# A change to a kernel

A Trainium2 kernel in raw Bass. Each change is traced through the code before it is run; then its result is given, and at the end why.

## The inputs

From the reference program:

~~~python
D_MODEL = 1024
BATCH = 1
SEQ = 1024
DEPTH = 2
GRID_W = 64
CTX_LEN = 256
EPS = 1e-6
Q_BLOCK = 128
ROPE_THETA = 10000.0
F32 = jnp.float32
POOL_WINDOWS = (2, 4, 8, 16)
POOL_GROUP = D_MODEL // 8
POOL_WIDTH = POOL_GROUP * len(POOL_WINDOWS)
DIFF_HEADS = 4
DIFF_HEAD_DIM = 64
DIFF_V_DIM = 2 * DIFF_HEAD_DIM
DIFF_QK_WIDTH = DIFF_HEADS * 2 * DIFF_HEAD_DIM
DIFF_WIDTH = DIFF_HEADS * DIFF_V_DIM
AB_IN_WIDTH = POOL_WIDTH + 2 * DIFF_QK_WIDTH + DIFF_WIDTH
AB_OUT_WIDTH = POOL_WIDTH + DIFF_WIDTH
MLA_HEADS = 16
MLA_NOPE = 64
MLA_ROPE = 32
MLA_QK = MLA_NOPE + MLA_ROPE
MLA_V = 64
MLA_Q_RANK = 384
MLA_KV_RANK = 256
FFN_HIDDEN = -(-(8 * D_MODEL) // (3 * 256)) * 256
N_AB = (DEPTH + 1) // 2
N_MLA = DEPTH // 2
kernel_name = "hybrid_pool_diffattn_mla_prefix_dit"
~~~

The reference program's inputs, by name, type and shape:

~~~text
x: float32 [1, 1024, 1024]
c: float32 [1, 1024]
ctx: float32 [1, 256, 1024]
c_ctx: float32 [1024]
mod_w: float32 [2, 1024, 6144]
mod_b: float32 [2, 6144]
norm_mix_g: float32 [2, 1024]
norm_ffn_g: float32 [2, 1024]
ffn_w_gate: float32 [2, 1024, 2816]
ffn_w_up: float32 [2, 1024, 2816]
ffn_w_down: float32 [2, 2816, 1024]
ab_w_in: float32 [1, 1024, 2048]
ab_w_out: float32 [1, 1024, 1024]
pool_w: float32 [1, 4, 128, 128]
pool_scale: float32 [1, 512]
diff_q_norm_g: float32 [1, 64]
diff_k_norm_g: float32 [1, 64]
diff_lam_q1: float32 [1, 64]
diff_lam_k1: float32 [1, 64]
diff_lam_q2: float32 [1, 64]
diff_lam_k2: float32 [1, 64]
diff_subln_g: float32 [1, 128]
mla_w_dq: float32 [1, 1024, 384]
mla_q_lat_g: float32 [1, 384]
mla_w_uq: float32 [1, 384, 1536]
mla_w_dkv: float32 [1, 1024, 288]
mla_kv_lat_g: float32 [1, 256]
mla_w_ukv: float32 [1, 256, 2048]
mla_q_norm_g: float32 [1, 96]
mla_k_norm_g: float32 [1, 96]
mla_w_out: float32 [1, 1024, 1024]
~~~

## The kernel

This version passes the check below. Parts that the changes do not touch are left out, as marked.

~~~python
from contextlib import ExitStack
import numpy as np
import concourse.bass as bass
from concourse import mybir
F32 = mybir.dt.float32
F32R = mybir.dt.float32r
ALU = mybir.AluOpType
ACT = mybir.ActivationFunctionType
AX = mybir.AxisListType
D = 1024
KT = D // 128
LAT, CTX = 1024, 256
T = LAT + CTX
# ... lines 14 to 16 left out
HEADS0, HD0 = 4, 64
# ... lines 18 to 28 left out
RANGES = ((0, LAT, 0), (LAT, T, 1))
TT = T // 128
# ... lines 31 to 33 left out
    at = 0
# ... lines 35 to 75 left out
    return eng.Fori(0, n)
def load_block(e, sp, p, i, j, src):
    sp.wait_ge(e.split_done, p.number(i, j) + 1)
    s = p.slots[j]
    sp.dma_start(e.raw[:, s, 0:src.shape[1]], src).then_inc(e.raw_full[s], 16)
def settle_pool(e):
    e.nc.gpsimd.tensor_tensor(e.spare[:, 0:1], e.ident[:, 0:1], e.ident[:, 0:1], ALU.mult)
def split_block(e, pool, p, i, j, n):
    nc, s, num = e.nc, p.slots[j], p.number(i, j)
    pool.wait_ge(e.raw_full[s], p.filled(i, j))
    pool.wait_ge(e.w_used, num + 1)
    settle_pool(e)
    nc.gpsimd.tensor_scalar(e.whi[:, s, 0:n], e.raw[:, s, 0:n], 1.0, 1.0, ALU.mult, ALU.mult).then_inc(e.split_hi, 1)
    pool.wait_ge(e.split_hi, num + 1)
    nc.gpsimd.tensor_tensor(e.wlo[:, s, 0:n], e.raw[:, s, 0:n], e.whi[:, s, 0:n].bitcast(F32),
                            ALU.subtract).then_inc(e.split_done, 1)
def block_ready(e, pe, p, i, j):
    pe.wait_ge(e.split_done, p.number(i, j) + 1 + RING)
def block_used(e, eng, p, i, j):
    eng.wait_ge(e.w_used, p.number(i, j) + 1 + RING)
def free_at_start(eng, counts):
    for s, n in counts:
        eng.sem_inc(s, n)
def products(nc, out, pairs):
    n = 3 * len(pairs)
    at = 0
    for sh, sl, mh, ml in pairs:
        for a, b in ((sh, mh), (sh, ml), (sl, mh)):
            last = nc.tensor.matmul(out, a, b, start=at == 0, stop=at == n - 1)
            at += 1
    return last
def weight_pairs(e, s, m, acts, kt=KT):
    w = lambda buf, k: buf[:, s, k * m:(k + 1) * m]
# ... lines 109 to 115 stand in the diff
        sb, sem = e.phase(ctx)
        mx, nb = sb("a0_max", [128, 4, 2, 2], F32), sb("a0_negmax", [128, 4, 2], F32)
        s0, s1 = sb("a0_sum0", [128, 2, 10], F32), sb("a0_sum1", [128, 2], F32)
# ... lines 119 to 125 stand in the diff
            return 8 * (n // 10) + min(n % 10, 8)
        def scores_in(n):
            h, q = divmod(n, 10)
            if n >= N:
                return None
            if n == 0 or 1 <= q < 8:
                return n
            return n + 2 if q == 8 and h + 1 < HEADS0 else None
        def unit(J, k):
            return first_unit[J] + k if 0 <= J < PAIR_COUNT and k < len(PAIRS0[J % 5]) else None
        def pair_of(u):
            J = max(y for y in range(PAIR_COUNT) if first_unit[y] <= u)
            return J, u - first_unit[J]
        def work_in(n):
            if n % 2:
                J = (n - 3) // 2
                a = [("u", unit(J - 1, 4)), ("v", unit(J - 1, 3))]
                b = [("u", unit(J, 0)), ("v", unit(J - 1, 4)), ("u", unit(J, 1))]
            else:
                J = (n - 4) // 2
                a = [("u", unit(J, 2)), ("v", unit(J, 0))]
                b = [("u", unit(J, 3)), ("v", unit(J, 1)), ("v", unit(J, 2))]
            return [[x for x in y if x[1] is not None] for y in (a, b)]
        SUMS_AT = [10 * h + 17 for h in range(HEADS0 - 1)] + [N + 2]
        SCALES_AT = [[min(10 * h + x, N + 1) for x in (19, 20, 21, 22, 23)] for h in range(HEADS0 - 1)] + [[N + 3] * 5]
        def extras_in(n):
            return ([("s", h) for h in range(HEADS0) if SUMS_AT[h] == n]
                    + [("b", h, p) for h in range(HEADS0) for p in range(5) if SCALES_AT[h][p] == n])
        def turns_of(work):
            return [x for x in work if x[0] == "u"]
        def outs_of(work):
            return [pair_of(x[1])[0] for x in work if x[0] == "v" and x[1] + 1 == first_unit[pair_of(x[1])[0] + 1]]
        turn_order = [x for n in range(PERIODS) for y in (*work_in(n), extras_in(n)) for x in y if x[0] != "v"]
        turn_index = {x: i for i, x in enumerate(turn_order)}
# ... lines 160 to 165 left out
        with nc.Block() as block:
            @block.sync
            def _(sp):
                def values(h):
                    if h >= 2:
                        sp.wait_ge(s["pv"], 21 * (h - 1))
                    sp.dma_start(vs[:, h % 2, :, :].rearrange("p t v -> p (t v)"), S["v0"][h, :, :]).then_inc(s[f"v{h % 2}"], 16)
                values(0)
                for h in range(1, HEADS0):
# ... lines 175 to 192 left out
            def _(pe):
# ... lines 194 to 196 left out
                        pe.wait_ge(e.pre_q, 64)
                    else:
                        pe.wait_ge(s[f"qk{h % 2}"], 192 * ((h + h % 2) // 2))
                def context(n):
                    h, q = divmod(n, 10)
                    if n:
                        pe.wait_ge(s["e0"], n)
                        pe.wait_ge(s["e1"], n)
                    for m in range(2):
                        for x in range(2):
                            last = nc.tensor.matmul(e.ps[:, CB + m * CTX:CB + (m + 1) * CTX], qs[h % 2][:, m, q * 128:(q + 1) * 128],
                                                    ks[h % 2][:, m, x, LAT:T], start=x == 0, stop=x == 1)
                    last.then_inc(s["ctx"], 1)
                def latent(n, m):
                    h, q = divmod(n, 10)
                    if n:
                        pe.wait_ge(s[f"e{m}"], n if q else n - 2)
                    for a in (0, BANK):
                        for x in range(2):
                            last = nc.tensor.matmul(e.ps[:, (M0, M1)[m] + a:(M0, M1)[m] + a + BANK],
                                                    qs[h % 2][:, m, q * 128:(q + 1) * 128], ks[h % 2][:, m, x, a:a + BANK],
                                                    start=x == 0, stop=x == 1)
                    last.then_inc(s[f"lat{m}"], 1)
                def bank_free(x):
                    if turn_index[x] < 2:
                        return
                    y = turn_order[turn_index[x] - 2]
                    if y[0] == "u":
                        pe.wait_ge(s["copy"], y[1] + 1)
                    elif y[0] == "s":
                        pe.wait_ge(s["vv"], y[1] + 1)
                    else:
                        pe.wait_ge(s["tmp"], 5 * y[1] + y[2] + 1)
# ... lines 230 to 237 stand in the diff
                            at = tbank(("u", u)) + x * 256 + y * 128
                            last = nc.tensor.transpose(e.ps[:, at:at + 128], P[:, (2 * J + y) % RING_P, key * 128:(key + 1) * 128],
                                                       e.ident[:])
                    last.then_inc(s["turn"], 1)
                def value(u):
                    J, k = pair_of(u)
                    h = J // 5
# ... lines 245 to 250 stand in the diff
                    for x, key in enumerate(PAIRS0[J % 5][k]):
                        last = nc.tensor.matmul(e.ps[:, OB:OB + 256], vs[:, h % 2, key, :], pt[:, u % PT, x * 256:x * 256 + 256],
                                                start=k == 0 and x == 0, stop=k == len(PAIRS0[J % 5]) - 1 and x == 1)
                    last.then_inc(s["pv"], 1)
                def extra(x):
                    bank_free(x)
                    if x[0] == "s":
                        h = x[1]
                        pe.wait_ge(s["sq"], 5 * h + 5)
                        for q in range(10):
                            last = nc.tensor.matmul(e.ps[:, tbank(x) + q:tbank(x) + q + 1], sq[:, h % 2, q * 128:(q + 1) * 128], e.sel[:, 2:3],
                                                    start=True, stop=True)
                    else:
                        _, h, p = x
                        pe.wait_ge(s["rd"], h + 1)
                        for y, q in enumerate(tiles(h, p)):
                            last = nc.tensor.transpose(e.ps[:, tbank(x) + y * 128:tbank(x) + (y + 1) * 128],
                                                       rd[:, q:q + 1].broadcast_to([128, 128]), e.ident[:])
                    last.then_inc(s["turn"], 1)
                def units(work):
                    for kind, u in work:
                        (turn if kind == "u" else value)(u)
                for n in range(PERIODS):
                    a, b = work_in(n)
                    t = scores_in(n)
                    if t is not None:
                        if t % 10 == 0:
                            arrived(t // 10)
                        latent(t, 0)
                    units(a)
                    if n < N:
                        context(n)
                    if t is not None:
                        latent(t, 1)
                    units(b)
                    for x in extras_in(n):
                        extra(x)
            @block.scalar
            def _(act):
                def exps(n, m):
                    h, q = divmod(n, 10)
                    a = 0 if q < 8 else LAT
                    if m == 0:
                        if n >= RING_P:
                            act.wait_ge(s["turn"], last_turn(n - RING_P) + 1)
                        act.wait_ge(s["n0"], n + 1)
                        src, dst = e.ps[:, M0 + a:M0 + T], P[:, n % RING_P, a:T]
# ... lines 298 to 305 stand in the diff
                        total = s1[:, n % 2:n % 2 + 1]
                    nc.scalar.activation(dst, src, ACT.Exp, bias=nb[:, n % 4, m:m + 1], accum_out=total).then_inc(s[f"e{m}"], 1)
                def copy(x):
                    u = x[1]
                    if u == 0:
                        for y in range(4):
                            act.wait_ge(e.ustored[y], 48)
                    act.wait_ge(s["turn"], turn_index[x] + 1)
                    if u >= PT:
                        act.wait_ge(s["pv"], u - PT + 1)
                    nc.scalar.activation(pt[:, u % PT, :], e.ps[:, tbank(x):tbank(x) + BANK], ACT.Copy).then_inc(s["copy"], 1)
                def copy_out(J):
                    h, p = divmod(J, 5)
                    act.wait_ge(s["pv"], first_unit[J + 1])
                    if h >= 2:
                        act.wait_ge(s["tmp"], 5 * (h - 2) + p + 1)
                    nc.scalar.activation(o_sb[:, h % 2, 256 * p:256 * p + 256], e.ps[:, OB:OB + 256], ACT.Copy).then_inc(s["out"], 1)
                def normed(h, p):
                    x = 5 * h + p
                    act.wait_ge(s["tmp"], x + 1)
                    nc.scalar.activation(ahi[:, h, 256 * p:256 * p + 256], tmp[:, x % 2, :], ACT.Copy).then_inc(s["nhi"], 1)
                for n in range(PERIODS):
                    a, b = work_in(n)
                    for x in turns_of(a):
                        copy(x)
                    for J in outs_of(a):
                        copy_out(J)
                    if n < N:
                        exps(n, 0)
                    for x in turns_of(b)[:1]:
                        copy(x)
                    for J in outs_of(b):
                        copy_out(J)
                    if n < N:
                        exps(n, 1)
                    for x in turns_of(b)[1:]:
                        copy(x)
                    for x in extras_in(n - 1):
                        if x[0] == "s":
                            act.wait_ge(s["vv"], x[1] + 1)
                            nc.scalar.activation(sd[:], vv[:], ACT.Sqrt).then_inc(s["sd"], 1)
                    for x in extras_in(n):
                        if x[0] == "b":
                            normed(*x[1:3])
            @block.vector
            def _(dve):
                def top(n, m):
                    dve.wait_ge(s[f"lat{m}"], latents_before(n) + 1)
                    nc.vector.tensor_reduce(mx[:, n % 4, m, 0:1], e.ps[:, (M0, M1)[m]:(M0, M1)[m] + LAT], AX.X, ALU.max)\
                      .then_inc(s[f"top{m}"], 1)
                def context_top(n):
                    dve.wait_ge(s["ctx"], n + 1)
                    src = e.ps[:, CB:CB + 2 * CTX].rearrange("p (m k) -> p m k", m=2)
                    if n % 10 < 8:
                        nc.vector.tensor_reduce(mx[:, n % 4, :, 1], src, AX.X, ALU.max).then_inc(s["topc"], 1)
                    else:
                        nc.vector.tensor_reduce(nb[:, n % 4, :], src, AX.X, ALU.max, negate=True).then_inc(s["n0"], 1)
                def negative(n, m):
                    dve.wait_ge(s[f"top{m}"], latents_before(n) + 1)
                    dve.wait_ge(s["topc"], latents_before(n) + 1)
                    nc.vector.tensor_reduce(nb[:, n % 4, m:m + 1], mx[:, n % 4, m, :], AX.X, ALU.max, negate=True).then_inc(s[f"n{m}"], 1)
                def factor(n):
                    x = n % 2
                    dve.wait_ge(s["e0"], n + 1)
                    dve.wait_ge(s["e1"], n + 1)
# ... lines 371 to 392 stand in the diff
                        h = x[1]
                        nc.vector.scalar_tensor_tensor(ev[:], s0[:, h % 2, :], EPS, s0[:, h % 2, :], ALU.mult, ALU.mult).then_inc(s["ev"], 1)
                        dve.wait_ge(s["ev"], h + 1)
                        nc.vector.scalar_tensor_tensor(vv[:], e.ps[:, tbank(x):tbank(x) + 10], 1.0 / VD0, ev[:], ALU.mult, ALU.add)\
                          .then_inc(s["vv"], 1)
                        return
                    _, h, p = x
                    y = 5 * h + p
                    if y >= 2:
                        dve.wait_ge(s["nhi"], y - 1)
                        dve.wait_ge(s["nlo"], y - 1)
                    nc.vector.scalar_tensor_tensor(tmp[:, y % 2, :], o_sb[:, h % 2, 256 * p:256 * p + 256], e.subln[:, 0:1],
                                                   e.ps[:, tbank(x):tbank(x) + 256], ALU.mult, ALU.mult).then_inc(s["tmp"], 1)
                for n in range(PERIODS):
                    t = scores_in(n)
                    if t is not None:
                        top(t, 0)
                    if n < N:
                        context_top(n)
                        if n % 10 < 8:
                            negative(n, 0)
                            if n and n % 10 == 0:
                                negative(n, 1)
                    if 1 <= n <= N:
                        factor(n - 1)
                    if t is not None:
                        top(t, 1)
                        if t == n:
                            negative(n, 1)
                    if 1 <= n <= N:
                        join(n - 1)
                    for J in (*outs_of(work_in(n - 1)[1]), *outs_of(work_in(n)[0])):
                        square(J)
                    for x in extras_in(n - 1):
                        if x[0] == "s":
                            dve.wait_ge(s["sd"], x[1] + 1)
                            if x[1]:
                                dve.wait_ge(s["turn"], turn_index["b", x[1] - 1, 4] + 1)
                            nc.vector.reciprocal(rd[:], sd[:]).then_inc(s["rd"], 1)
                    for x in extras_in(n):
# ... lines 433 to 454 stand in the diff
                            nc.gpsimd.memset(pooled[0][:, 0:3, a:b], 0.0).then_inc(e.pool_zero, 1)
                        split_block(e, pool, mixp, 0, 0, 1024)
                    for x in extras_in(n):
                        if x[0] == "b":
                            normed_low(*x[1:3])
POOL_SEGS = ((PAD, 0, LAT), (3 * PAD + LAT, LAT, CTX))
POOL_W = LAT + CTX + 4 * PAD
POOL_PADS = ((0, PAD), (PAD + LAT, 3 * PAD + LAT), (POOL_W - PAD, POOL_W))
def load_pooled(e, sp, u, g):
    for at, a, n in POOL_SEGS:
        sp.dma_start(u[:, g, at:at + n], e.scratch["u0"][g, :, a:a + n]).then_inc(e.pool_in[g], 16)
def pool_mixer(e, ahi, alo, residual, x_dram, pooled, parts, weights):
    nc = e.nc
    W, G = POOL_W, len(WINDOWS)
    u, pw, edge = pooled
    minus, scaled = weights
    with ExitStack() as ctx:
        sb, sem = e.phase(ctx)
        s = {x: sem("pm_" + x) for x in ("zero", "minus", "scaled", "sum", "src", "y", "hi", "lo", "x")}
        def moved(a):
            return PAD + a if a < LAT else 3 * PAD + a
        def final(g):
            return parts[2 * (g % 2) + (WINDOWS[g] // 2).bit_length() % 2]
        with nc.Block() as block:
            @block.sync
            def _(sp):
                load_pooled(e, sp, u, G - 1)
                for k in range(KT):
                    sp.dma_start(residual[:, k, :], x_dram[k, :, :]).then_inc(s["x"], 16)
                e.clear_old(sp)
                sp.wait_ge(s["x"], 16 * KT)
            @block.gpsimd
            def _(pool):
# ... lines 488 to 560 left out
def heads1(e, cqh, cql, ckh, ckl, krt, ssb, spare):
    nc, S = e.nc, e.scratch
    KQ, KK = Q_RANK // 128, KV_RANK // 128
    NQ = HEADS1 * QK1
# ... lines 565 to 569 left out
        at, taken = taken, taken + n
        ap = spare[:, at:at + n]
        return ap if len(shape) == 1 else ap.rearrange("p (a b) -> p a b", b=shape[1])
    sq, ra, rb = view(NQ), view(HEADS1, ROPE), view(HEADS1, ROPE)
# ... lines 574 to 577 left out
    at = (TT + 1) * ROPE
    krot = e.squares[:, at:at + TT * ROPE].rearrange("p (t f) -> p t f", f=ROPE)
    with ExitStack() as ctx:
# ... lines 581 to 586 left out
        at = e.ahead_at + 16 * NQ
# ... lines 588 to 594 left out
        s = {x: sem("h1_" + x) for x in (
            "cons", "whi", "wlo", "tab", "pre", "sw", "rc", "prep", "unitq", "unitk", "unitv", "sqq", "sqk", "ssq", "ssk",
            "sdq", "sdk", "rq", "rk", "rkr", "qs", "ks", "ra", "qrot", "kr", "turn", "hi", "lo", "vhi", "vlo")}
# ... lines 598 to 622 left out
        with nc.Block() as block:
# ... lines 624 to 663 left out
            def _(pool):
# ... lines 665 to 691 left out
                def rope_k(t):
                    x = kn[:, t % 4, :].rearrange("p (h d) -> p h d", d=QK1)
                    pool.wait_ge(s["rkr"], t + 1)
                    if t >= 4:
                        pool.wait_ge(s["turn"], 16 * (t // 2) - 16)
# ... lines 697 to 704 left out
            def _(pe):
# ... lines 706 to 732 left out
                def turn(t, u):
# ... lines 734 to 752 left out
                    last.then_inc(s["turn"], 1)
                for t in range(TT + 2):
                    for n in range(3):
                        if t < QT:
                            query(t, n)
                        turn(t, n)
                    for n in range(2):
                        if t < TT:
                            key(t, n)
                        turn(t, 3 + n)
                    if t < TT:
                        value(t, 0)
                    turn(t, 5)
                    turn(t, 6)
                    if t < TT:
                        value(t, 1)
                    turn(t, 7)
            @block.scalar
            def _(act):
# ... lines 772 to 774 left out
                def high(t, u):
# ... lines 776 to 779 left out
                    act.wait_ge(s["turn"], n + 1)
# ... lines 781 to 784 left out
                def square_q(t):
# ... lines 786 to 788 left out
                    nc.scalar.activation(sq[:, 0:NQ], e.ps[:, QB:QB + NQ], ACT.Square).then_inc(s["sqq"], 1)
                def square_k(t):
# ... lines 791 to 795 left out
                    nc.scalar.activation(sq[:, 0:2 * BANK], e.ps[:, KB:KB + 2 * BANK], ACT.Square).then_inc(s["sqk"], 1)
# ... lines 797 to 836 left out
            def _(dve):
# ... lines 838 to 849 left out
                def sum_q(t, half):
# ... lines 851 to 854 left out
                    nc.vector.tensor_reduce(ssq[:, 8 * half:8 * half + 8],
                                            sq[:, half * NQ // 2:(half + 1) * NQ // 2].rearrange("p (h d) -> p h d", d=QK1),
                                            AX.X, ALU.add).then_inc(s["ssq"], 1)
                def sum_k(t):
# ... lines 859 to 861 left out
                    nc.vector.tensor_reduce(ssk, sq[:, 0:2 * BANK].rearrange("p (h d) -> p h d", d=NOPE), AX.X, ALU.add)\
                      .then_inc(s["ssk"], 1)
                def scale_q(t, half):
                    if half == 0:
# ... lines 866 to 870 left out
                        if t >= 4:
                            dve.wait_ge(s["turn"], 16 * (t // 2) - 24)
# ... lines 873 to 877 left out
                def scale_k(t):
# ... lines 879 to 885 left out
                    if t >= 4:
                        dve.wait_ge(s["turn"], 16 * (t // 2) - 16)
# ... lines 888 to 900 left out
                nc.vector.tensor_tensor(krb_sq(krt, sq), krt, krt, ALU.mult).then_inc(s["pre"], 1)
# ... lines 902 to 905 left out
                nc.vector.tensor_reduce(ssr, krb_sq(krt, sq), AX.X, ALU.add).then_inc(s["pre"], 1)
# ... lines 907 to 939 left out
def attention1(e, oh, ol, residual, mixp, w_out, ring_at):
    nc, S = e.nc, e.scratch
    with ExitStack() as ctx:
        sb, sem = e.phase(ctx)
        qs = nc.alloc_sbuf_tensor_at("a1_q", [128, 2, 2, LAT], F32R, offset=ring_at)
        ks = nc.alloc_sbuf_tensor_at("a1_k", [128, 2, 2, T], F32R, offset=ring_at + 16 * LAT)
# ... lines 946 to 948 left out
        raw, rec, whole = sb("a1_raw", [128, LAT], F32), sb("a1_recip", [64, LAT], F32), sb("a1_whole", [128, LAT], F32)
        top, neg = sb("a1_top", [128, QT, 3], F32), sb("a1_negmax", [128, QT], F32R)
        ident = sb("a1_ident", [128, 128], F32R)
        s = {x: sem("a1_" + x) for x in ("early", "unit", "zero", "qk0", "qk1", "v0", "v1", "rows", "aux", "auxr", "neg", "st", "exp", "pl",
                                         "pv", "raw", "rec", "whole", "ohi", "out", "x")}
        OB, XB = 4 * BANK, 6 * BANK
# ... lines 955 to 969 left out
        with nc.Block() as block:
            @block.sync
            def _(sp):
                free_at_start(sp, [(s["qk0"], 32), (s["auxr"], 2), (s["exp"], 8), (s["pv"], 2), (s["raw"], 1),
                                   (s["whole"], 1), (s["ohi"], 1), (s["out"], 1), (s["neg"], 1)])
                def load(h, par, first):
# ... lines 976 to 985 left out
                    if not first:
                        sp.wait_ge(s["pv"], h * KS - KS + 2)
# ... lines 988 to 1004 left out
            def _(pe):
                def aux(g, par, u, first=False):
                    bank = XB + (u % 2) * BANK
                    if first:
                        bank = (XB, XB + BANK, OB, OB + BANK)[u % 4]
# ... lines 1010 to 1031 left out
                    else:
                        for x in range(2):
                            q = unit(u)[0] + x
                            last = nc.tensor.matmul(e.ps[:, bank + x * CTX:bank + (x + 1) * CTX],
                                                    qs[0:QK1, par, 0, q * 128:(q + 1) * 128],
                                                    ks[0:QK1, par, 0, LAT:T], start=True, stop=True)
# ... lines 1038 to 1047 left out
                def value(h, par, kk, x):
# ... lines 1049 to 1055 left out
                    o = OB + a
# ... lines 1057 to 1059 left out
                    if x == 1:
                        last.then_inc(s["pv"], 1)
# ... lines 1062 to 1084 left out
            def _(dve):
                def read_aux(g, par, u, first=False):
                    bank = (XB, XB + BANK, OB, OB + BANK)[u % 4] if first else XB + (u % 2) * BANK
# ... lines 1088 to 1096 left out
                    else:
                        nc.vector.tensor_reduce(top[:, q:q + 2, c], e.ps[:, bank:bank + BANK].rearrange("p (q k) -> p q k", k=CTX),
# ... lines 1099 to 1114 left out
                def recip(g, x):
# ... lines 1116 to 1118 left out
                    nc.vector.reciprocal(rec[:, x * 128:(x + 1) * 128], raw[64:128, x * 128:(x + 1) * 128]).then_inc(s["rec"], 1)
                def divide(g, par):
                    dve.wait_ge(s["rec"], g * QT + QT)
                    dve.wait_ge(s["out"], g + 1)
                    nc.vector.tensor_tensor(whole[64 * par:64 * par + 64, :], raw[0:64, :], rec[:, :],
# ... lines 1124 to 1138 left out
            def _(act):
                def step(h, par, tiles, kk, more):
                    k = h * KS + kk
                    for x in range(2):
                        act.wait_ge(s["st"], k * 2 + x + 1)
                        if x == 0:
                            act.wait_ge(s["pv"], k + 1)
# ... lines 1146 to 1153 left out
                def copy_out(g):
                    act.wait_ge(s["pv"], g * KS + KS + 2)
                    act.wait_ge(s["whole"], g + 1)
                    nc.scalar.activation(raw[:, :], e.ps[:, OB:OB + LAT], ACT.Copy).then_inc(s["raw"], 1)
# ... lines 1158 to 1185 left out
def krb_sq(krt, sq):
    return sq[:, 0:TT * ROPE].rearrange("p (t f) -> p t f", f=ROPE)
# ... lines 1188 to 1194 left out
def mixer_ffn(e, name, stream, h, hi, lo, n_tok, w_out, w_ffn, layer, hidden, latents=None, out=None, mixp=None, split=0):
# ... lines 1196 to 1209 left out
    jobs = [(P, m, c) for P, cs in enumerate(passes) for m in range(KT) for c in cs]
# ... lines 1211 to 1214 left out
    with ExitStack() as ctx:
# ... lines 1216 to 1221 left out
        if latents:
            sq, tmp = sb(f"{name}_sq", [128, 2, BANK], F32), sb(f"{name}_tmp", [128, 3, BANK], F32)
# ... lines 1224 to 1227 left out
        else:
# ... lines 1229 to 1233 left out
            sq, junk = whole[:, 2, 4:6, :], whole[:, 3, 4:6, :].rearrange(flat)
# ... lines 1235 to 1240 left out
        cond2 = total[:, 0:1024], (sq[:].rearrange(flat) if latents else None)
        own, rest = (24, 32) if layer == 0 else (72, 80)
        rms, rstd = sb(f"{name}_rms", [128, TT], F32), sb(f"{name}_rstd", [128, TT], F32)
        s = {x: sem(f"{name}_{x}") for x in ("chunk", "res", "sq", "add", "sum", "rms", "rstd", "bc", "tmp", "nhi", "nwhole",
# ... lines 1245 to 1250 left out
        if latents:
            e.ahead = nc.alloc_sbuf_tensor_at("h1_qn", [128, 4, NQ1], F32, offset=e.ahead_at)
            t = {x: sem(f"{name}_t_{x}") for x in ("sq", "acc", "sum", "rms", "rstd", "bc", "tmp", "nhi", "nwhole", "lo0", "lo1",
                                                   "chunk", "lsq", "hi", "lo", "kr", "add", "lsum", "turn", "krt", "ss", "spill")}
# ... lines 1255 to 1262 left out
        else:
# ... lines 1264 to 1268 left out
            def slot(pos):
# ... lines 1270 to 1286 left out
        def mixed(eng, J):
            P, m, c = jobs[J]
            if c == passes[P][-1]:
                block_used(e, eng, mixp, 0, P * KT + m)
# ... lines 1291 to 1303 left out
        for m in range(0, KT, 2):
            uses += [[(x, a, w, 0)] for x in (m, m + 1) for a, w in chunks[:2]]
            if n == 3:
                uses.append([(m, LAT, CTX, 0), (m + 1, LAT, CTX, CTX)])
        NB = len(uses)
        if latents:
            last_uses = [[(m, a, w, 0)] for a, w in chunks[:2] for m in range(KT)]
            last_uses += [[(m, LAT, CTX, 0), (m + 1, LAT, CTX, CTX)] for m in range(0, KT, 2)]
# ... lines 1312 to 1317 left out
        with nc.Block() as block:
# ... lines 1319 to 1381 left out
            def _(pool):
# ... lines 1383 to 1414 left out
                def half(i, old, pos, of):
                    free(i, old, pos)
                    settle(pos)
                    nc.gpsimd.tensor_scalar(wh[:, slot(pos), :], of, 1.0, 1.0, ALU.mult, ALU.mult).then_inc(s["half_hi"], 1)
                    pool.wait_ge(s["half_hi"], i * HALVES + pos + 1)
                    nc.gpsimd.tensor_tensor(wl[:, slot(pos), :], of, wh[:, slot(pos), :].bitcast(F32), ALU.subtract).then_inc(s["half"], 1)
                def combine(i, x, dst, a, b, op):
                    nc.gpsimd.tensor_tensor(dst, a, b, op).then_inc(s["wsum"], 1)
                    pool.wait_ge(s["wsum"], i * 8 + x + 1)
# ... lines 1424 to 1427 left out
                def pair(i, old, j, at, x0, between):
# ... lines 1429 to 1435 left out
                    combine(i, x0, spare[:, :], a11, a21, ALU.subtract)
                    combine(i, x0 + 1, a21, a21, a22, ALU.add)
                    pool.wait_ge(s["half"], i * HALVES + at[0] + 1)
                    combine(i, x0 + 2, a11, a21, a11, ALU.subtract)
# ... lines 1440 to 1442 left out
                    combine(i, x0 + 3, spare[:, :], a12, a11, ALU.subtract)
# ... lines 1444 to 1478 left out
                def accumulate(x):
                    pool.wait_ge(t["sq"], square_count(x) + 1)
# ... lines 1481 to 1483 left out
                    nc.gpsimd.tensor_tensor(dst, dst, sq[:, square_slot(x), :], ALU.add).then_inc(t["acc"], 1)
# ... lines 1485 to 1501 left out
            def _(pe):
# ... lines 1503 to 1527 left out
                for J, (P, m, c) in enumerate(jobs):
                    a, w = chunks[c]
                    if c == passes[P][0]:
                        block_ready(e, pe, mixp, 0, P * KT + m)
                    if J >= 6:
                        pe.wait_ge(s["res"], J - 5)
                    last = products(nc, e.ps[:, bank(J):bank(J) + w],
                                    weight_pairs(e, mixp.slots[P * KT + m], 128, lambda k: (hi[:, k, a:a + w], lo[:, k, a:a + w])))
                    final = c == passes[P][-1]
                    last.then_inc(e.w_used if final else s["chunk"], 1)
                    if P == 1 and final and m == 0:
                        norm_sums(s, 0, False)
                    if P == 1 and final and m == 1:
# ... lines 1541 to 1587 left out
                def product(i, pos, idx, P):
                    pe.wait_ge(s["half"], i * HALVES + pos + 1)
                    bank = pbank[idx]
                    first_, c_ = {1: (0, 0), 2: (4, 0), 3: (4, 1), 5: (0, 1)}.get(P, (None, None))
                    for k in range(4):
                        if first_ is not None:
                            mh, ml = (v[:, first_ + k, c_ * BANK:(c_ + 1) * BANK] for v in (hi, lo))
                        else:
                            mh, ml = (factor[:, k, x, :] for x in {4: (1, 2), 6: (0, 3), 7: (5, 4)}[P])
                        w = slice(k * 128, (k + 1) * 128)
                        for x, (a, b) in enumerate(((wh, mh), (wh, ml), (wl, mh))):
                            last = nc.tensor.matmul(e.ps[:, bank:bank + BANK], a[:, slot(pos), w], b, start=k == 0 and x == 0,
                                                    stop=k == 3 and x == 2)
                    last.then_inc(s["product"], 1)
                def down_halves(i, c, at):
# ... lines 1603 to 1605 left out
                    for x in range(c * NB // 2, (c + 1) * NB // 2):
# ... lines 1607 to 1610 left out
                        products(nc, e.ps[:, o:o + w], [(wh[:, slot(at[z]), f], wl[:, slot(at[z]), f], hh[:, z, a:a + w], hl[:, z, a:a + w])
# ... lines 1612 to 1629 left out
                def up_products(i):
                    pe.wait_ge(s["gadd"], i * 7 + 7)
                    for x, P in enumerate((1, 2, 6, 7, 5, 4, 3)):
                        if x == 6:
                            pe.wait_ge(s["first"], i * 2 + 2)
                        product(i, UP[x], 7 + x, P)
# ... lines 1636 to 1662 left out
                def turn(c):
# ... lines 1664 to 1670 left out
                    last.then_inc(t["turn"], 1)
                for x, (j, c) in enumerate(ljobs):
# ... lines 1673 to 1691 left out
                    if j == Q0:
                        turn(c)
                    if (j, c) == (Q0 + 1, 0):
                        turn(2)
# ... lines 1696 to 1702 left out
            def _(act):
# ... lines 1704 to 1720 left out
                def square(J):
                    P, m, c = jobs[J]
# ... lines 1723 to 1730 left out
                    nc.scalar.activation(sq[:, x % 2, 0:w], h[:, m, a:a + w], ACT.Square).then_inc(s["sq"], 1)
# ... lines 1732 to 1746 left out
                for J, (P, m, c) in enumerate(jobs):
                    square(J)
                    if P == 0 and latents and m in (2, 4, 6):
                        row(m // 2)
                    if P == 0 and not latents and 1 <= m <= KT - ROWS:
                        row(m + 1)
                    if P == 1 and c == passes[P][-1]:
# ... lines 1754 to 1824 left out
                def tail_square(x):
                    act.wait_ge(s["out"], (pairs - 1) * NB + x + 3)
                    y = square_count(x)
                    if x < 16:
                        m, a, w, _ = last_uses[x][0]
                        src = h[:, m, a:a + w]
                        dst = total[:, a:a + w] if x in (0, 8) else sq[:, y % 2, :]
                    else:
                        m = last_uses[x][0][0]
                        src = h[:, m:m + 2, LAT:T]
                        dst = (part[:, 0:BANK] if x == 16 else sq[:, y % 2, :]).rearrange("p (m t) -> p m t", m=2)
# ... lines 1836 to 1840 left out
                    nc.scalar.activation(dst, src, ACT.Square).then_inc(t["sq"], 1)
                def evict(x):
# ... lines 1843 to 1853 left out
                    if j == Q0 + 1:
                        act.wait_ge(t["turn"], 3 if c else 2)
# ... lines 1856 to 1880 left out
            def _(dve):
# ... lines 1882 to 1905 left out
                def residual(J):
                    P, m, c = jobs[J]
# ... lines 1908 to 1912 left out
                def add(J):
                    P, m, c = jobs[J]
# ... lines 1915 to 1918 left out
                    dve.wait_ge(s["sq"], x + 1)
                    if m > 1:
                        dve.wait_ge(s["add"], x)
                    nc.vector.tensor_tensor(total[:, a:a + w], total[:, a:a + w], sq[:, x % 2, 0:w], ALU.add).then_inc(s["add"], 1)
# ... lines 1923 to 1940 left out
                for J, (P, m, c) in enumerate(jobs):
# ... lines 1942 to 1946 left out
                    if P == 0 and latents and m % 2:
                        row(m // 2, cond1)
                    if P == 0 and not latents:
# ... lines 1950 to 1952 left out
                    if P == 1 and c == passes[P][-1]:
# ... lines 1954 to 2006 left out
                def gate_adds(i):
                    p0, p1, _ = part_at
                    dve.wait_ge(s["lo"], i * 4 + 4)
                    dve.wait_ge(s["first"], i * 2 + 1)
                    for x, (idx, dst, of) in enumerate(((1, quarter[0, 0], p0), (2, p0, p0), (3, p1, p0), (4, quarter[1, 1], p1), (4, p0, p0),
                                                        (5, quarter[1, 0], p1), (6, quarter[0, 1], p0))):
# ... lines 2013 to 2020 left out
                def up_pair(i):
                    p0, p1, p2 = part_at
# ... lines 2023 to 2037 left out
                    add(3, 10, p1, p0)
                    dve.wait_ge(s["uprod"], i * 4 + 5)
                    add(4, 11, p2, p1)
# ... lines 2041 to 2043 left out
                    add(6, 12, p1, p1)
                    gated_product(2, p1)
# ... lines 2046 to 2119 left out
                def turned(c):
                    a, w = CHUNKS[c]
                    dve.wait_ge(t["turn"], c + 1)
# ... lines 2123 to 2137 left out
                        nc.vector.tensor_tensor(tot[:, a:a + w], tot[:, a:a + w], part[:, a:a + w], ALU.add).then_inc(t["add"], 1)
# ... lines 2139 to 2162 left out
def front(e, hi, lo, x, qs, ks):
# ... lines 2164 to 2166 left out
    H = HEADS0
    with ExitStack() as ctx:
# ... lines 2169 to 2178 left out
        at = -(-nc.sbuf_base // 32) * 32
        sq = sb("f_sq", [128, 2, 768], F32)
# ... lines 2181 to 2183 left out
        FOUTS = 5
# ... lines 2185 to 2187 left out
        gr = e.squares[:, QT * 2 * HD0:T].rearrange("p (y f) -> p y f", y=2)
# ... lines 2189 to 2191 left out
        ss, sd, rr = (unset[:, 32 + 8 * y:40 + 8 * y] for y in range(3))
        prod, lexp, ldif = unset[:, 56:58], unset[:, 58:60], unset[:, 60:61]
        names = ("gains", "silu", "lamp", "lams", "lame", "lamd", "mraw", "mused", "mods", "modb", "whi", "wlo", "vdone",
                 "cond", "condb", "tab", "tabs", "sq", "add", "sqb", "addb", "addc", "sum", "rms", "rstd", "bc", "tmp", "nhi", "nwhole",
                 "lo0", "lo1", "proj", "vcopy", "squ", "ssum", "root", "rec", "scaled", "ra", "rot", "turn", "hi", "lo", "ut")
# ... lines 2197 to 2232 left out
        with nc.Block() as block:
            @block.sync
            def _(sp):
# ... lines 2236 to 2245 left out
                def store_v(t):
                    slot = ordinal["v", t] % FOUTS
                    sp.wait_ge(s["vcopy"], t + 1)
                    dst = S["v0"].rearrange("h p (t v) -> t p h v", v=VD0)
                    for y in range(2):
                        sp.dma_start(dst[t, :, 2 * y:2 * y + 2, :], oh[:, slot, y * 256:y * 256 + 256].rearrange("p (h v) -> p h v", h=2)
                                     .bitcast(F32)).then_inc(stored[slot], 16)
                def store_turn(n):
                    j, u, slot = n % 10 // 2, n % 2, ordinal["t", n] % FOUTS
                    dst = S["k0" if n < 10 else "q0"]
                    sp.wait_ge(s["lo"], n + 1)
                    for y, buf in enumerate((oh, ol)):
                        sp.dma_start(dst[2 * u:2 * u + 2, y, :, 256 * j:256 * j + 256].rearrange("h p t -> p h t"),
                                     buf[:, slot, :].rearrange("p (h t) -> p h t", h=2).bitcast(F32))\
                          .then_inc(stored[slot], 16)
# ... lines 2261 to 2290 left out
                for k in range(KT):
                    sp.dma_start(x[:, k, BANK:T], e.dram["x"][k, :, BANK:T]).then_inc(xb[k], 16)
# ... lines 2293 to 2323 left out
            def _(pool):
# ... lines 2325 to 2364 left out
                for k in range(1, KT):
# ... lines 2366 to 2368 left out
                    nc.gpsimd.tensor_tensor(total[:, LAT:T], total[:, LAT:T], sq[:, k % 2, BANK:768], ALU.add).then_inc(s["addc"], 1)
# ... lines 2370 to 2400 left out
            def _(pe):
# ... lines 2402 to 2436 left out
                def turn(n):
# ... lines 2438 to 2447 left out
                    last.then_inc(s["turn"], 1)
# ... lines 2449 to 2469 left out
                for i, (p, t) in enumerate(SEQ0):
# ... lines 2471 to 2475 left out
                    for n in TURNS0.get(i, ()):
                        turn(n)
# ... lines 2478 to 2480 left out
            def _(act):
# ... lines 2482 to 2508 left out
                def square_rest(k):
                    act.wait_ge(xb[k], 16)
                    if k == 0:
                        nc.scalar.activation(total[:, BANK:T], x[:, k, BANK:T], ACT.Square).then_inc(s["sqb"], 1)
# ... lines 2513 to 2516 left out
                    nc.scalar.activation(sq[:, k % 2, :], x[:, k, BANK:T], ACT.Square).then_inc(s["sqb"], 1)
# ... lines 2518 to 2532 left out
                def group_root(g):
                    act.wait_ge(s["ssum"], g + 1)
                    if g:
                        act.wait_ge(s["rec"], g)
                    nc.scalar.activation(sd, ss, ACT.Sqrt, bias=e.eps[:, 0:1], scale=1.0 / HD0).then_inc(s["root"], 1)
                def turn_high(n):
                    o = ordinal["t", n]
                    act.wait_ge(s["turn"], n + 1)
# ... lines 2541 to 2560 left out
                for k in range(KT):
                    act.wait_ge(xa[k], 16)
                    if k == 0:
                        nc.scalar.activation(total[:, 0:BANK], x[:, k, 0:BANK], ACT.Square).then_inc(s["sq"], 1)
# ... lines 2565 to 2567 left out
                    nc.scalar.activation(sq[:, k % 2, 0:BANK], x[:, k, 0:BANK], ACT.Square).then_inc(s["sq"], 1)
# ... lines 2569 to 2624 left out
            def _(dve):
# ... lines 2626 to 2659 left out
                def add(k, part):
                    a, b = ((0, BANK), (BANK, 2 * BANK))[part]
                    dve.wait_ge(s[("sq", "sqb")[part]], k + 1)
                    if k > 1:
                        dve.wait_ge(s[("add", "addb")[part]], k - 1)
                    nc.vector.tensor_tensor(total[:, a:b], total[:, a:b], sq[:, k % 2, 0:BANK], ALU.add)\
# ... lines 2666 to 2671 left out
                def group_scale(p, t):
# ... lines 2673 to 2676 left out
                    nc.vector.reciprocal(rr, sd).then_inc(s["rec"], 1)
                    dve.wait_ge(s["rec"], g + 1)
                    if g >= 4:
                        dve.wait_ge(s["turn"], (g - 4) // 2 * 2 + 2)
# ... lines 2681 to 2703 left out
                nc.vector.tensor_scalar(e.neg_lam, ldif, -LAM_INIT, None, ALU.add).then_inc(s["gains"], 1)
# ... lines 2705 to 2794 left out
def program(nc, dram, out):
# ... lines 2796 to 2798 left out
    with top:
# ... lines 2800 to 2802 left out
        e.scratch = {n: nc.dram_tensor("scratch_" + n, shape, dt, kind="Internal").ap() for n, shape, dt in (
            ("q0", (HEADS0, 2, 128, T), F32), ("k0", (HEADS0, 2, 128, T), F32),
            ("v0", (HEADS0, 128, TT * VD0), F32), ("u0", (HEADS0, 128, T), F32),
            ("q1", (HEADS1 * 2, QK1, LAT), F32), ("k1", (HEADS1 * 2, QK1, T), F32),
            ("v1", (2, TT, 128, HEADS1 * VD1), F32), ("h", (KT, 128, LAT), F32))}
        e.ps = top.enter_context(nc.psum_tensor("ps", [128, 8 * BANK], F32))
        e.vec, e.ident, e.sel = sb("vec", [128, NVEC], F32), sb("ident", [128, 128], F32), sb("sel", [128, 130], F32)
        small = sb("small", [128, 8], F32)
        e.eps, e.neg_lam, e.subln, e.qg0, e.qg1, e.spare = (small[:, x:x + 1] for x in range(6))
        e.mod = sb("mod", [128, DEPTH * 48, 2], F32)
        e.squares = sb("squares", [128, T], F32)
# ... lines 2814 to 2835 left out
        def acts(c, name, n_tok=T, tiles=KT):
# ... lines 2837 to 2840 left out
        ks = [at_left(f"a0_k{x}", 139264 - 30720 * x, [128, 2, 2, T], F32R) for x in range(2)]
        qs = [at_left(f"a0_q{x}", 159744 - 30720 * x, [128, 2, T], F32R) for x in range(2)]
        with ExitStack() as c:
            hi = e.sbuf(c)("mix0_hi", [128, KT, T], F32R)
            at = -(-nc.sbuf_base // 32) * 32
            x = e.sbuf(c)("x0", [128, KT, T], F32)
            lo = nc.alloc_sbuf_tensor_at("mix0_lo", [128, KT, T], F32R, offset=at)
            front(e, hi, lo, x, qs[0], ks[0])
        late = ExitStack()
        h = late.enter_context(nc.sbuf_tensor("residual0", [128, KT, T], F32, side="right"))
        at, size = nc.sbuf_top, 4 * LAT * Q_RANK // 128
# ... lines 2852 to 2854 left out
        with ExitStack() as c:
            hid = e.sbuf(c)("hidden0", [128, 4, T], F32R)
            with ExitStack() as c2:
                hi, lo = acts(c2, "mixed0")
                P, p1 = at_left("a0_p", 0, [128, 6, T], F32), at_left("a0_p1", 30720, [128, T], F32)
                sq, vs = at_left("a0_sq", 194560, [128, 2, T], F32), at_left("a0_v", 61440, [128, 2, TT, VD0], F32)
                pt = at_left("a0_pt", 169984, [128, 6, BANK], F32)
                o_sb, tmp = at_left("a0_o", 182272, [128, 2, T], F32), at_left("a0_tmp", 192512, [128, 2, 256], F32)
                gated_at, ring_at = 102400, 102400 + 8 * T
# ... lines 2864 to 2877 left out
                attention0(e, qs, ks, vs, P, (e.squares, p1), pt, o_sb, sq, tmp, hi[:, 4:8, :], lo[:, 4:8, :], (u, pw, edge), mixp, dram["w_out0"])
                gated = e.sbuf(c2)("gated0", [128, 2, T], F32)
# ... lines 2880 to 2885 left out
                mixer_ffn(e, "l0", stream, h, hi, lo, T, dram["w_out0"], dram["w_ffn"][0], 0,
# ... lines 2887 to 2919 left out
def _feature_major(v):
    return v.reshape(-1, 128).T
def _lay_out(i):
    A = {k: np.asarray(v) for k, v in i.items()}
    d = {}
    d["x"] = np.ascontiguousarray(np.concatenate([A["x"][0], A["ctx"][0]]).T.reshape(KT, 128, T))
# ... lines 2926 to 2958 left out
    tab = np.concatenate([c1, s1]).T
    tab = np.concatenate([tab, np.broadcast_to(np.repeat(np.array([1.0, 0.0], np.float32), ROPE), (CTX, 2 * ROPE))])
# ... lines 2961 to 2967 left out
    put("cond", np.stack([A["c"][0].reshape(KT, 128), A["c_ctx"].reshape(KT, 128)], axis=1).reshape(2 * KT, 128).T)
# ... lines 2969 to 2982 left out
    c0, s0 = _rope(HD0)
    d["rope_tab0"] = np.concatenate([c0, s0]).T.reshape(QT, 128, 2 * HD0).transpose(1, 0, 2)
# ... lines 2985 to 2999 left out
~~~

## The check

Each version is built for the chip and then run in the instruction-level simulator with its race detector on. The run must end, and the outputs must be finite and agree with the reference within bounds. A version can fail by a data race, a semaphore race, a deadlock, NaN or inf, wrong values, a read of memory that it has not written, or a refusal by the build. The simulator fills memory that was never written with NaN and refuses most reads of bytes that still belong to an earlier tile.

## Change 1, to the kernel above

~~~diff
--- before.py
+++ after.py
@@ -109,7 +109,7 @@
     return [(w(e.whi, k), w(e.wlo, k), *acts(k)) for k in range(kt)]
 def attention0(e, qs, ks, vs, P, p1, pt, o_sb, sq, tmp, ahi, alo, pooled, mixp, w_out):
     nc, S = e.nc, e.scratch
-    N, PT, RING_P, SHARE = 10 * HEADS0, 6, 6, LAT // 2
+    N, PT, RING_P = 10 * HEADS0, 6, 6
     PAIR_COUNT, PERIODS = 5 * HEADS0, 10 * HEADS0 + 12
     first_unit = [sum(len(PAIRS0[y % 5]) for y in range(J)) for J in range(PAIR_COUNT + 1)]
     with ExitStack() as ctx:
@@ -119,7 +119,7 @@
         r1, cc = sb("a0_recip", [128, 2], F32), sb("a0_factor", [128, 2], F32)
         ev, vv, sd, rd = (sb("a0_" + y, [128, 10], F32) for y in ("eps2", "mean", "root", "rstd"))
         s = {x: sem("a0_" + x) for x in ("qk0", "qk1", "v0", "v1", "lat0", "lat1", "ctx", "top0", "top1", "topc", "n0", "n1", "e0", "e1",
-                                         "rec", "cc", "mul", "comb", "join", "turn", "copy", "pv", "out", "sq", "ev", "vv", "sd", "rd",
+                                         "rec", "cc", "comb", "turn", "copy", "pv", "out", "sq", "ev", "vv", "sd", "rd",
                                          "tmp", "nhi", "nlo")}
         M0, CB, M1, TB, OB = 0, 2 * BANK, 2 * BANK + 2 * CTX, 5 * BANK, 7 * BANK
         def latents_before(n):
@@ -230,8 +230,7 @@
                 def turn(u):
                     J, k = pair_of(u)
                     if k == 0:
-                        pe.wait_ge(s["comb"], latents_before(2 * J + 2))
-                        pe.wait_ge(s["join"], 2 * J + 2)
+                        pe.wait_ge(s["comb"], 2 * J + 2)
                     bank_free(("u", u))
                     for x, key in enumerate(PAIRS0[J % 5][k]):
                         for y in range(2):
@@ -245,6 +244,7 @@
                     if k == 0:
                         if J:
                             pe.wait_ge(s["out"], J)
+                            pe.wait_ge(s["sq"], J)
                         if J % 5 == 0:
                             pe.wait_ge(s[f"v{h % 2}"], 16 * (h // 2 + 1))
                     pe.wait_ge(s["copy"], u + 1)
@@ -298,8 +298,7 @@
                         total = s0[:, h % 2, q:q + 1]
                     else:
                         if n >= 2:
-                            act.wait_ge(s["comb"], latents_before(n - 1))
-                            act.wait_ge(s["join"], n - 1)
+                            act.wait_ge(s["comb"], n - 1)
                         if q < 8:
                             act.wait_ge(s["n1"], latents_before(n) + 1)
                         src, dst = e.ps[:, M1 - CTX:M1 + LAT - a], p1[n % 2][:, 0:T - a]
@@ -371,22 +370,23 @@
                     nc.vector.reciprocal(r1[:, x:x + 1], s1[:, x:x + 1]).then_inc(s["rec"], 1)
                     dve.wait_ge(s["rec"], n + 1)
                     if n >= 2:
-                        dve.wait_ge(s["comb"], latents_before(n - 1))
-                    nc.vector.scalar_tensor_tensor(cc[:, x:x + 1], r1[:, x:x + 1], e.neg_lam[:, 0:1], s0[:, n // 10 % 2, n % 10:n % 10 + 1],
-                                                   ALU.mult, ALU.mult).then_inc(s["cc"], 1)
+                        dve.wait_ge(s["comb"], n - 1)
+                    nc.vector.tensor_scalar(cc[:, x:x + 1], r1[:, x:x + 1], e.neg_lam[:, 0:1], s0[:, n // 10 % 2, n % 10:n % 10 + 1],
+                                            ALU.mult, ALU.mult).then_inc(s["cc"], 1)
                 def join(n):
-                    x, a, b = n % 2, *((LAT - SHARE, LAT) if n % 10 < 8 else (LAT, T))
-                    at = CTX + a if n % 10 < 8 else 0
+                    x, slot = n % 2, n % RING_P
                     dve.wait_ge(s["cc"], n + 1)
-                    y = P[:, n % RING_P, a:b]
-                    nc.vector.scalar_tensor_tensor(y, p1[x][:, at:at + b - a], cc[:, x:x + 1], y, ALU.mult, ALU.add).then_inc(s["join"], 1)
+                    for a, b, at in ((0, LAT, CTX), (LAT, T, 0)) if n % 10 < 8 else ((LAT, T, 0),):
+                        y = P[:, slot, a:b]
+                        last = nc.vector.scalar_tensor_tensor(y, p1[x][:, at:at + b - a], cc[:, x:x + 1], y, ALU.mult, ALU.add)
+                    last.then_inc(s["comb"], 1)
                 def square(J):
                     h, p = divmod(J, 5)
                     dve.wait_ge(s["out"], J + 1)
                     if h >= 2:
                         dve.wait_ge(s["turn"], turn_index["s", h - 2] + 1)
-                    o = o_sb[:, h % 2, 256 * p:256 * p + 256]
-                    nc.vector.tensor_tensor(sq[:, h % 2, 256 * p:256 * p + 256], o, o, ALU.mult).then_inc(s["sq"], 1)
+                    nc.vector.tensor_tensor(sq[:, h % 2, 256 * p:256 * p + 256], e.ps[:, OB:OB + 256], o_sb[:, h % 2, 256 * p:256 * p + 256],
+                                            ALU.mult).then_inc(s["sq"], 1)
                 def extra(x):
                     dve.wait_ge(s["turn"], turn_index[x] + 1)
                     if x[0] == "s":
@@ -433,22 +433,12 @@
                         extra(x)
             @block.gpsimd
             def _(pool):
-                def combine(n):
-                    x, slot, w = n % 2, n % RING_P, LAT - SHARE
-                    pool.wait_ge(s["cc"], n + 1)
-                    nc.gpsimd.tensor_scalar(p1[x][:, 0:CTX + w], p1[x][:, 0:CTX + w], cc[:, x:x + 1], 1.0, ALU.mult,
-                                            ALU.mult).then_inc(s["mul"], 1)
-                    pool.wait_ge(s["mul"], latents_before(n) + 1)
-                    nc.gpsimd.tensor_tensor(P[:, slot, 0:w], P[:, slot, 0:w], p1[x][:, CTX:CTX + w], ALU.add)
-                    nc.gpsimd.tensor_tensor(P[:, slot, LAT:T], P[:, slot, LAT:T], p1[x][:, 0:CTX], ALU.add).then_inc(s["comb"], 1)
                 def normed_low(h, p):
                     x = 5 * h + p
                     pool.wait_ge(s["nhi"], x + 1)
                     nc.gpsimd.tensor_tensor(alo[:, h, 256 * p:256 * p + 256], tmp[:, x % 2, :], ahi[:, h, 256 * p:256 * p + 256].bitcast(F32),
                                             ALU.subtract).then_inc(s["nlo"], 1)
                 for n in range(PERIODS):
-                    if 1 <= n <= N and (n - 1) % 10 < 8:
-                        combine(n - 1)
                     if n == N + 2:
                         pool.wait_ge(s["ctx"], N)
                         for a, b in POOL_PADS:
~~~

### Trace

**Step 1. Hunks in order.**
- Hunk 1: drops the constant `SHARE`; `N = 40`, `PT = 6`, `RING_P = 6` stay.
- Hunk 2: drops semaphores `mul` and `join`; `comb` stays.
- Hunk 3 (PE `turn`): the waits on `comb` and `join` become `comb >= 2*J + 2`.
- Hunk 4 (PE `value`): at `k == 0` and `J > 0`, adds `pe.wait_ge(s["sq"], J)`.
- Hunk 5 (ACT `exps(n, 1)`): waits `comb >= n - 1` before reusing `p1[n % 2]`.
- Hunk 6 (DVE): `factor` waits `comb >= n - 1` and computes `cc` with `tensor_scalar`; `join` covers the whole row in two instructions, the last of which increments `comb`; `square` reads PSUM `OB` times `o_sb`.
- Hunk 7 (Pool): removes `combine`, with its waits on `cc` and `mul`.

**Step 2. Removed names.** The printed uses of `SHARE`, `mul` and `join` (as a semaphore) all sit in changed or removed lines. Pool's remaining waits in the loop are `ctx`, `nhi` and those of the block split. Nothing printed still waits on a semaphore that has lost its producer.

**Step 3. New count of `comb`.** `join(n - 1)` runs for `1 <= n <= N`, so `join(0)` to `join(39)` each add 1. After `join(n)` the value is n + 1. `turn` for pair J reads tiles 2J and 2J+1 and needs 2J + 2, which matches. `exps(n, 1)` reuses the `p1` slot of tile n - 2, and `join(n - 2)` brings `comb` to n - 1, which matches. Before, context tiles (q of 8 and 9) did not count in `comb`, hence `latents_before`; now they do, so the plain index is right.

**Step 4. Extents in `join`.** For q < 8 the ranges are P[0:1024] with p1[256:1280], and P[1024:1280] with p1[0:256]. In `exps(n, 1)` the source begins at `M1 - CTX` for a = 0, so `p1` holds context first and then latents, in agreement. For q of 8 or 9 the range is P[1024:1280] with p1[0:256]. All stay inside T = 1280. The two instructions write disjoint columns.

**Step 5. Operands of the new DVE instructions.** `tensor_scalar` takes two [128, 1] pointer scalars, `e.neg_lam` and a column of `s0`, both F32; the Trainium skill's VectorE page asks that two such scalars share a dtype, and they do. `square` has one PSUM input and one SBUF input; the PSUM page allows at most one tensor input from PSUM. Both are legal.

**Step 6. Does the new read of `OB` have cover?** `square(J)` waits `out >= J + 1`, so ACT's read in `copy_out(J)` has finished and the two do not share the bank at once. On the other side PE must not start pair J + 1 in `OB` before DVE has read it; hunk 4's wait is what does that. The memory side is therefore ordered. What remains is whether PE may wait there without blocking DVE.

**Step 7. Where does `square(0)` stand?** The head has 21 units, as `sp.wait_ge(s["pv"], 21 * (h - 1))` shows: four latent-query pairs over ten key tiles, five units each, and one context pair with one unit. The definition of `PAIRS0` is left out, but 21 with at most five units per pair (`work_in` issues k = 0 to 4) and 10 key tiles taken two at a time fits only this for the latent pairs. So `first_unit[1] = 5`.

Run `work_in` by hand:
- n = 4 (J = 0): a = u(0,2), v(0,0); b = u(0,3), v(0,1), v(0,2).
- n = 5 (J = 1): a = u(0,4), v(0,3); b = u(1,0), v(0,4), u(1,1).
- n = 6 (J = 1): a = u(1,2), v(1,0); b = u(1,3), v(1,1), v(1,2).

`outs_of` yields pair 0 only for unit 4, that is v(0,4), in part b of period 5. DVE's loop calls `square` for `outs_of(work_in(n - 1)[1])` and `outs_of(work_in(n)[0])`. At n = 5 these are part b of period 4 and part a of period 5: neither holds unit 4. At n = 6 the first is part b of period 5: `square(0)`. So `square(0)` comes in DVE iteration 6 and no sooner.

**Step 8. Where does PE wait for it?** In period 6 PE issues `latent(6, 0)`, then `units(a)`: `turn` of u(1,2), then `value` of v(1,0). For that unit k = 0 and J = 1, so PE stops at `pe.wait_ge(s["out"], 1)` and then the new `pe.wait_ge(s["sq"], 1)`. Only after `units(a)` does PE reach `if n < N: context(n)`, whose last matmul raises `ctx` to 7, and then `latent(6, 1)`.

**Step 9. What does DVE do before `square(0)` in iteration 6?** In order: `top(6, 0)`, which passes because `latent(6, 0)` was issued; then `context_top(6)` with `dve.wait_ge(s["ctx"], 7)`. `ctx` stands at 6 after contexts 0 to 5. DVE stops there. `square(0)` lies further on, behind `negative`, `factor(5)`, `top(6, 1)` and `join(5)`.

So PE waits for `sq >= 1`, which only DVE's `square(0)` gives; DVE waits for `ctx >= 7`, which only PE's `context(6)` gives. Each stands behind the other in program order. The old code had only `out >= 1` here, supplied by ACT in period 5 part b, so there was no such cycle.

**Step 10. Can another engine break it?** ACT in period 6 performs the copy of u(1,2), then `exps(6, 0)`, which waits `n0 >= 7`, given by DVE's `negative(6, 0)` after `context_top(6)`. ACT stops too. Pool and SP increment neither `ctx` nor `sq`. Nothing frees the cycle.

**Step 11. Is period 6 reached?** `turn(u(0,0))` at n = 3 needs `comb >= 2`, from `join(1)` in DVE iteration 2; that iteration needs `latent(2, 1)`, issued by PE in period 2, and `exps(1, 1)`, which has no `comb` wait. `exps(5, 1)` needs `comb >= 4` from `join(3)` in iteration 4. Values of pair 0 take no `sq` wait. Hence the earlier periods run, and the stall falls at period 6 on every schedule.

**Step 12. Weighing.** Numbering, extents and operands of the merged `join` hold, and the `OB` read is guarded on both sides. The guard itself closes a cycle between PE and DVE. It depends only on program order, so it is certain. The forecast is a deadlock in attention 0, with PE at `sq >= 1` and DVE at `ctx >= 7`.

Verdict before the run: it deadlocks (chance of passing: 3 in 100).

### Result

The version deadlocked.

~~~text
DeadlockException: Deadlock detected!
simulate(): machine quiescent with 20 timeline(s) still parked — deadlock:
  core 0 I-2874: parked on SemWait { wait: SyncWait { sync_type: semaphore, id: 206, ant_name: Some("a0_ctx"), wait_mode: sem_ge_imm, wait_value: Some(10), wait_reg: None }, receive_overhead_ns: 0 }
  core 0 I-3162: parked on SemWait { wait: SyncWait { sync_type: semaphore, id: 221, ant_name: Some("a0_sq"), wait_mode: sem_ge_imm, wait_value: Some(1), wait_reg: None }, receive_overhead_ns: 12 }
  core 0 I-4482: parked on SemWait { wait: SyncWait { sync_type: semaphore, id: 210, ant_name: Some("a0_n0"), wait_mode: sem_ge_imm, wait_value: Some(7), wait_reg: None }, receive_overhead_ns: 8 }
  core 0 I-5120: parked on SemWait { wait: SyncWait { sync_type: semaphore, id: 206, ant_name: Some("a0_ctx"), wait_mode: sem_ge_imm, wait_value: Some(7), wait_reg: None }, receive_overhead_ns: 7 }
  core 0 I-5908: parked on SemWait { wait: SyncWait { sync_type: semaphore, id: 227, ant_name: Some("a0_nhi"), wait_mode: sem_ge_imm, wait_value: Some(1), wait_reg: None }, receive_overhead_ns: 35 }
[cut]
~~~

## Trying a fix

Steps 8 to 10 found it: `a0_sq` parked at 1 is PE in period 6, `a0_ctx` at 7 is DVE, `a0_n0` at 7 is ACT. The repair must put `square(J)` ahead of `context_top(n)`; hunk 4's guard of `OB` must stay.

~~~diff
--- before.py
+++ after.py
@@ -408,4 +408,6 @@
                     if t is not None:
                         top(t, 0)
+                    for J in (*outs_of(work_in(n - 1)[1]), *outs_of(work_in(n)[0])):
+                        square(J)
                     if n < N:
                         context_top(n)
@@ -422,6 +424,4 @@
                     if 1 <= n <= N:
                         join(n - 1)
-                    for J in (*outs_of(work_in(n - 1)[1]), *outs_of(work_in(n)[0])):
-                        square(J)
                     for x in extras_in(n - 1):
                         if x[0] == "s":
~~~

`square(0)` now needs only `out >= 1`, which ACT gives in period 5, so `sq` reaches 1 before DVE asks for `ctx >= 7`. For pair 4, `square(3)` precedes `square(4)` in iteration 12, and PE's value of that pair needs nothing later from DVE. The new risk is DVE waiting earlier on ACT's `copy_out`; its printed waits reach back only to earlier DVE iterations. Left-out lines, and hidden faults in the merged `join`, remain the smaller doubt. Chance of passing: 88 in 100.

The patched version passed the check.

The run confirms that `square(J)` ahead of `context_top(n)` cures the deadlock (not run on a chip). The change stays whole; DVE gives up running `context_top(n)` to `join(n - 1)` before waiting on `out`. "must" is too strong: by the code PE could issue `context(n)` and `latent(t, 1)` before `units(a)`, not run. "only to earlier DVE iterations" fails for pair 4: its `pv` needs `square(3)`, same iteration.

## Why change 1 failed

The rule comes from the code: each engine runs its stream in order, and two engines waited on each other. Before the change `square` read `o_sb` alone, so PE needed no `sq` before reusing `OB`: `out`, raised by ACT, was enough.

A chip would hang too: the debugging page names an unsatisfiable set of semaphore waits as a cause of hangs. Not run on a chip.

The trace in hindsight. The forecast of the trace was right. Steps 7 to 9 decided it: they placed `square(0)` and the added wait in their engines' program order.

Step 7 inferred `first_unit[1]` = 5 from the 21 units per head, because `PAIRS0` is left out; the stall at the predicted values agrees. The merged `join` and the `comb` counts of steps 3 and 4 stay in the patched version, which passed in the simulator, as does the guard of `OB` from step 6.

To carry over. When a wait on another engine is added, find where the releasing instruction stands in its engine's program order. Check that neither it nor anything before it waits, directly or through a further engine, for work that the newly waiting engine issues after the added wait.
